# A change to a kernel

A Trainium2 kernel in Tile. Each change is traced through the code before it is run; then its result is given, and at the end why.

## The inputs

From the reference program:

~~~python
D_MODEL = 1024
BATCH = 1
SEQ = 256
DEPTH = 2
N_A_LAYERS = DEPTH // 2
N_B_LAYERS = DEPTH - N_A_LAYERS
A_HEADS = 8
A_DK = 128
A_DV = 128
A_KEY_W = A_HEADS * A_DK
A_VAL_W = A_HEADS * A_DV
A_CONV_CH = 2 * A_KEY_W + A_VAL_W
A_IN_W = A_CONV_CH + A_VAL_W + 2 * A_HEADS
CONV_W = 4
CHUNK = 64
B_HEADS = 8
B_DH = 128
B_W = B_HEADS * B_DH
MOBA_BLOCK = 256
MOBA_TOPK = 3
Q_SUB = 32
N_BUCKETS = 32
MAX_DIST = 2048
EPS = 1e-6
kernel_name = "hybrid_gdn_moba_yoco"
_drawn_inputs = setup_inputs
def setup_inputs(seed: int = 0) -> dict:
    key = jax.random.key(seed)
    ks = jax.random.split(key, 16)
    f32 = jnp.float32
    na, nb = N_A_LAYERS, N_B_LAYERS
    def gain(k, shape):
        return 1.0 + 0.01 * jax.random.normal(k, shape, f32)
    x = jax.random.normal(ks[0], (BATCH, SEQ, D_MODEL), f32)
    a_norm_g = gain(ks[1], (na, D_MODEL))
    a_w_in = jax.random.normal(ks[2], (na, D_MODEL, A_IN_W), f32) * D_MODEL ** -0.5
    a_conv_w = jax.random.normal(ks[3], (na, CONV_W, A_CONV_CH), f32) * CONV_W ** -0.5
    a_log = jnp.log(jax.random.uniform(ks[4], (na, A_HEADS), f32, 1.0, 16.0))
    dt = jnp.exp(jax.random.uniform(ks[5], (na, A_HEADS), f32, math.log(1e-3), math.log(1e-1)))
    a_dt_bias = dt + jnp.log(-jnp.expm1(-dt))
    a_out_norm_g = gain(ks[6], (na, A_DV))
    a_w_out = jax.random.normal(ks[7], (na, A_VAL_W, D_MODEL), f32) * A_VAL_W ** -0.5
    kv_norm_g = gain(ks[8], (D_MODEL,))
    w_kv = jax.random.normal(ks[9], (D_MODEL, 2 * B_W), f32) * D_MODEL ** -0.5
    b_norm_g = gain(ks[10], (nb, D_MODEL))
    b_w_in = jax.random.normal(ks[11], (nb, D_MODEL, 2 * B_W), f32) * D_MODEL ** -0.5
    b_w_out = jax.random.normal(ks[12], (nb, B_W, D_MODEL), f32) * B_W ** -0.5
    rel_bias = 0.2 * jax.random.normal(ks[13], (N_BUCKETS, B_HEADS), f32)
    final_norm_g = gain(ks[14], (D_MODEL,))
    return {"x": x, "a_norm_g": a_norm_g, "a_w_in": a_w_in, "a_conv_w": a_conv_w, "a_log": a_log, "a_dt_bias": a_dt_bias, "a_out_norm_g": a_out_norm_g, "a_w_out": a_w_out, "kv_norm_g": kv_norm_g, "w_kv": w_kv, "b_norm_g": b_norm_g, "b_w_in": b_w_in, "b_w_out": b_w_out, "rel_bias": rel_bias, "final_norm_g": final_norm_g}
def setup_inputs(seed=0):
    import zlib
    import numpy as np
    out = dict(_drawn_inputs(seed))
    spreads = {}
    factors = {'a_norm_g': 6.071,
     'a_out_norm_g': 8.0,
     'kv_norm_g': 8.0,
     'b_norm_g': 8.0,
     'rel_bias': 3.314,
     'final_norm_g': 5.78}
    for name, (base, spread) in spreads.items():
        noise = np.random.default_rng([zlib.crc32(name.encode()), seed]).standard_normal(out[name].shape)
        drawn = base * np.exp(spread * noise) if base else spread * noise
        out[name] = jnp.asarray(drawn.astype(out[name].dtype))
    for name, factor in factors.items():
        out[name] = (out[name] * factor).astype(out[name].dtype)
    return out
~~~

## The kernel

This version passes the check below. Parts that the changes do not touch are left out, as marked.

~~~python
import math
from contextlib import contextmanager
import numpy as np
import concourse.bass as bass
import concourse.tile as tile
from concourse import mybir
from concourse._compat import with_exitstack
F32 = mybir.dt.float32
F32R = mybir.dt.float32r
BF16 = mybir.dt.bfloat16
AF = mybir.ActivationFunctionType
OP = mybir.AluOpType
AX = mybir.AxisListType
PSUM = bass.MemoryType.PSUM
DRAM = bass.MemoryType.DRAM
P = 128
T = 256
D = 1024
NK = 8
H = 8
M = 16
EPS = 1e-6
NEG = -1e30
SCALE = P ** -0.5
ATANH = [2.0 / (2 * k + 1) for k in range(8)]
C_R, C_KS, C_NM, C_II, C_X = 0, 128, 256, 384, 400
C_W = C_X + 512
G_ID, G_A, G_KV, G_B, G_O, G_CW, G_DT, G_AL, G_AB = 0, 128, 136, 144, 152, 153, 249, 257, 265
G_W = G_AB + 128
NF = 384
N_BUCKETS, MAX_DIST = 32, 2048
# ... lines 32 to 51 left out
def _chunks(w, nk, n):
    kk, nn = w.shape[0] // (nk * P), w.shape[1] // n
    return w.reshape(kk, nk, P, nn, n).transpose(3, 0, 2, 1, 4).reshape(nn * kk, P, nk * n)
N_CHUNKS = 40
NX = 8
N_WARM = 45
def _ns_pe(m, a, k):
    if m == "transpose":
        return 2 * P / 2.4 + 2
    rhs, lhs = a[2], a[1]
    n, w = rhs.free_size(), lhs.free_size()
    if lhs.dtype == F32R:
        c = max(n, 2 * w)
    elif lhs.dtype == F32:
        c = 4 * max(n, w) if w > 32 else 2 * max(n, w)
    else:
        c = max(n, 128)
    return c / 2.4 + 2
def _ns_act(m, a, k):
    t = (61 if a[1].space == PSUM else 112) + a[0].free_size()
    t = t / 1.2
    if isinstance(k.get("scale"), bass.AP) or isinstance(k.get("bias"), bass.AP):
        t += 93
    return t + (93 if "accum_out" in k else 0)
def _ns_dve(m, a, k):
    n = a[0].free_size()
# ... lines 78 to 82 left out
    elif m == "reciprocal":
        n *= 6
    elif m in ("tensor_copy", "tensor_scalar") and all(x.space != PSUM for x in aps):
        n /= 2
    t = (66 + n) / 0.96
    if m in ("tensor_scalar", "scalar_tensor_tensor") and any(isinstance(x, bass.AP) for x in a[2:3]):
        t += 60
    return t + (60 if "accum_out" in k else 0)
def _ns_pool(m, a, k):
    n = a[0].free_size()
    if m == "memset":
        return 60 + 0.85 * n
    return 300 + 165 * n if k.get("op") == OP.pow else 140 + 2.13 * n
_LAT = {("PE", "ACT"): 200, ("PE", "DVE"): 200, ("ACT", "PE"): 275, ("ACT", "DVE"): 135, ("ACT", "POOL"): 205,
        ("DVE", "ACT"): 150, ("DVE", "PE"): 235, ("DVE", "POOL"): 180, ("DVE", "DVE"): 127, ("ACT", "ACT"): 143,
        ("POOL", "POOL"): 88, ("POOL", "ACT"): 61, ("POOL", "DVE"): 61, ("POOL", "PE"): 150, ("PE", "PE"): 0}
_NS = {"PE": _ns_pe, "ACT": _ns_act, "DVE": _ns_dve, "POOL": _ns_pool}
class Op:
    __slots__ = ("i", "eng", "fn", "meth", "a", "k", "deps", "succ", "left", "ready", "tiles", "prio", "start", "end",
                 "ins")
class Engine:
    def __init__(self, sched, real, name):
        self.sched, self.real, self.name = sched, real, name
    def __getattr__(self, meth):
        return lambda *a, **k: self.sched.record(self, meth, a, k)
class Schedule:
    def __init__(self, tc):
        self.tc, self.ops, self.hist, self.tag_of, self.tags = tc, [], {}, {}, {}
        self.behind, self.bias = {}, 0
    def tile(self, pool, shape, dt, tag, bufs):
        t = pool.tile(shape, dt, tag=tag, name=tag, bufs=bufs)
        key = (id(pool), tag)
        self.tags.setdefault(key, {"bufs": bufs, "count": 0, "next": 0, "live": 0, "free": [0.0] * bufs})
        self.tag_of[t.tensor.name] = (key, None)
        return t
    def region(self, ap):
# ... lines 119 to 123 left out
        row = dims[0][0]
        p0, e0 = divmod(ap.offset, row) if row else (0, ap.offset)
        mask = 1 << e0
        for step, count in dims[1:]:
            n = 1
            while step and n < count:
                t = min(n, count - n)
                mask |= mask << (step * t)
                n += t
        return p0, p0 + dims[0][1], mask
    def record(self, eng, meth, a, k):
        o = Op()
        o.i, o.eng, o.fn, o.meth, o.a, o.k = len(self.ops), eng.name, getattr(eng.real, meth), meth, a, k
        o.prio = o.i + self.bias
        o.deps, o.succ, o.tiles = {}, [], []
# ... lines 139 to 144 left out
        for write, ap in sorted(acc, key=lambda z: z[0]):
# ... lines 146 to 155 left out
            for e in h:
                q, w, r0, r1, m = e
                if q != o.i and (write or w) and p0 < r1 and r0 < p1 and m & mask:
                    o.deps[q] = o.deps.get(q, False) or (w and not write)
                    if write and p0 <= r0 and r1 <= p1 and not (m & ~mask):
                        continue
                keep.append(e)
            keep.append((o.i, write, p0, p1, mask))
            self.hist[name] = keep
        if eng.name in self.behind:
            o.deps.setdefault(self.behind[eng.name], False)
        self.ops.append(o)
        return o
    @contextmanager
    def after(self, op):
        old = self.behind.get(op.eng)
        self.behind[op.eng] = op.i
        yield
        if old is None:
            del self.behind[op.eng]
        else:
            self.behind[op.eng] = old
    def plan(self):
        ops = self.ops
        left_of = {}
        for o in ops:
            o.left, o.ready = len(o.deps), 0.0
            for d in o.deps:
                ops[d].succ.append(o.i)
            for t in o.tiles:
                left_of[t] = left_of.get(t, 0) + 1
        last = dict.fromkeys(left_of, 0.0)
        clock = {"PE": 600.0, "ACT": 600.0, "DVE": 600.0, "POOL": 400.0, "SP": 100.0}
        hw = dma = 0.0
        table = None
        avail = {e: [] for e in clock}
        for o in ops:
            if not o.left:
                avail[o.eng].append(o)
        alloc = set()
        order = []
        def start(o):
            t = max(o.ready, clock[o.eng])
            for n in o.tiles:
                if n not in alloc:
                    key, pos = self.tag_of[n]
                    g = self.tags[key]
                    if pos != g["next"] or g["live"] >= g["bufs"]:
                        return None
                    t = max(t, min(g["free"]))
            return t
        while len(order) < len(ops):
            best = None
            for e, lst in avail.items():
                cand = []
                for o in lst:
                    t = start(o)
                    if t is not None:
                        cand.append((t, o.prio, o))
                if not cand:
                    continue
                t0 = min(c[0] for c in cand) + SLACK[e]
                p, t, o = min((c[1], c[0], c[2]) for c in cand if c[0] <= t0)
                if best is None or t < best[0]:
                    best = (t, o)
            t, o = best
            avail[o.eng].remove(o)
            for n in o.tiles:
                if n not in alloc:
                    alloc.add(n)
                    g = self.tags[self.tag_of[n][0]]
                    g["next"] += 1
                    g["live"] += 1
                    g["free"].remove(min(g["free"]))
            o.start = t
            if o.eng == "SP":
                clock["SP"] = t + 60
                hw = max(hw, t) + 450
                dma = max(dma, hw + 650) + o.a[0].free_size() * o.a[0].shape[0] * 4 / 360.0
                o.end = dma
            else:
                d = _NS[o.eng](o.meth, o.a, o.k)
                if o.eng == "ACT":
                    f = o.a[2] if len(o.a) > 2 else None
                    if f in (AF.Exp, AF.Silu) and f != table:
                        table = f
                        d += 1280
                o.end = clock[o.eng] = t + d
            order.append(o)
            for n in o.tiles:
                left_of[n] -= 1
                last[n] = max(last[n], o.end)
                if not left_of[n]:
                    g = self.tags[self.tag_of[n][0]]
                    g["live"] -= 1
                    g["free"].append(last[n] + 150)
            for q in o.succ:
                s = ops[q]
                if o.eng == "SP":
                    lat = 950
                elif s.eng == "SP":
                    lat = 150
                elif s.eng == o.eng:
                    lat = _LAT[o.eng, s.eng] if s.deps[o.i] else 0
                else:
                    lat = _LAT[o.eng, s.eng]
                s.ready = max(s.ready, o.end + lat)
                s.left -= 1
                if not s.left:
                    avail[s.eng].append(s)
        return order
    def issue(self):
        order = self.plan()
        with self.tc.manual_schedule():
            for o in order:
                o.ins = o.fn(*o.a, **o.k)
SLACK = {"PE": 60.0, "ACT": 60.0, "DVE": 60.0, "POOL": 0.0, "SP": 0.0}
@with_exitstack
def trunk(ctx, tc, xT_in, gains, wts, rel_bias, final_norm_g, cst, onehot, out):
    nc = tc.nc
    sch = Schedule(tc)
    V, A, G, PE, SP = (Engine(sch, e, n) for e, n in ((nc.vector, "DVE"), (nc.scalar, "ACT"), (nc.gpsimd, "POOL"),
                                                      (nc.tensor, "PE"), (nc.sync, "SP")))
    pool = lambda name, bufs, **k: ctx.enter_context(tc.tile_pool(name=name, bufs=bufs, **k))
    cp = pool("cp", 1)
    wraw, whi, wlo = pool("wraw", 3), pool("whi", 2), pool("wlo", 2)
    big = pool("big", 1)
    sm = pool("sm", 1)
    wk = pool("wk", 2)
    pacc = pool("pacc", 4, space=PSUM)
    pms = pool("pms", 4, space=PSUM)
    dr = pool("dr", 1, space=DRAM)
    def acc():
        return sch.tile(pacc, [P, 512], F32, "acc", 4)
    def ms():
        return sch.tile(pms, [P, 512], F32, "ms", 4)
    def bt(tag, shape, dt=F32):
        return sch.tile(big, shape, dt, tag, 1)
    def st(tag, shape, dt=F32):
        return sch.tile(sm, shape, dt, tag, 1)
    def wt(tag, shape, bufs):
        return sch.tile(wk, shape, F32, tag, bufs)
    def w2k(shape):
        return wt("w2k", shape, 3)
    def w1k(shape):
        return wt("w1k", shape, 9)
    def whk(shape):
        return wt("whk", shape, 10)
    def tiny(shape):
        return wt("tiny", shape, 8)
    raws, his, los = {}, {}, {}
    done = {}
    def dma(n, parts=1):
        if n < N_CHUNKS:
            raws[n] = sch.tile(wraw, [P, 2048], F32, "raw", 3)
            w = 2048 // parts
            for i in range(parts):
                SP.dma_start(raws[n][:, i * w:(i + 1) * w], wts[n][:, i * w:(i + 1) * w])
            done[n] = 0
    def piece(n):
        if n >= N_CHUNKS or done[n] >= 4:
            return
        i = done[n]
        if i == 0:
            his[n] = sch.tile(whi, [P, 2048], F32R, "hi", 2)
            los[n] = sch.tile(wlo, [P, 2048], F32R, "lo", 2)
        s = slice(512 * i, 512 * (i + 1))
        A.copy(his[n][:, s], raws[n][:, s])
        eng = G if LO_ENG(n, i) else V
        eng.tensor_tensor(los[n][:, s], raws[n][:, s], his[n][:, s].bitcast(F32), op=OP.subtract)
        done[n] += 1
    def LO_ENG(n, i):
        return n < 16 and i % 2 == 1
    def begin(n, nk):
        while done[n] < 4:
            piece(n)
        dma(n + 3)
        v = lambda t: t.rearrange("p (k c) -> p k c", k=nk)
        return v(his[n]), v(los[n])
    chains = []
    def tick():
        for c in list(chains):
            try:
                next(c)
            except StopIteration:
                chains.remove(c)
    def run(gen):
        for _ in gen:
            tick()
    def drain(c):
        while c in chains:
            tick()
    def cm_chunk(n, xh, xl, finish, k_outer=False):
        hi, lo = begin(n, NK)
        if k_outer:
            pss = [acc(), acc()]
            for k in range(NK):
                for j in range(2):
                    cc = slice(j * P, (j + 1) * P)
                    ps = pss[j][:, :T]
                    PE.matmul(ps, hi[:, k, cc], xh[:, k], start=(k == 0), stop=False)
                    PE.matmul(ps, lo[:, k, cc], xh[:, k], start=False, stop=False)
                    PE.matmul(ps, hi[:, k, cc], xl[:, k], start=False, stop=(k == NK - 1))
                if k % 2 == 1:
                    piece(n + 1)
                    yield
            for j in range(2):
                finish(j, pss[j][:, :T])
            return
        for j in range(2):
            cc = slice(j * P, (j + 1) * P)
            ps = acc()[:, :T]
            for u in range(2):
                for k in range(4 * u, 4 * u + 4):
                    PE.matmul(ps, hi[:, k, cc], xh[:, k], start=(k == 0), stop=False)
                    PE.matmul(ps, hi[:, k, cc], xl[:, k], start=False, stop=False)
                piece(n + 1)
                yield
            for k in range(NK):
                PE.matmul(ps, lo[:, k, cc], xh[:, k], start=False, stop=(k == NK - 1))
            finish(j, ps)
            yield
    def tm_pair(n, xh, xl, finish):
        pss = [acc(), acc()]
        for kh in range(2):
            hi, lo = begin(n + kh, 4)
            for k in range(4):
                kk = 4 * kh + k
                for i in range(2):
                    a_ = lambda t: t[:, kk, i * P:(i + 1) * P]
                    PE.matmul(pss[i], a_(xh), hi[:, k], start=(kk == 0), stop=False)
                    PE.matmul(pss[i], a_(xh), lo[:, k], start=False, stop=False)
                    PE.matmul(pss[i], a_(xl), hi[:, k], start=False, stop=(kk == NK - 1))
                    if i == 0:
                        piece(n + kh + 1)
                    if i == 1 and kk == NK - 1:
                        finish(pss)
                    yield
    cs = sch.tile(cp, [P, C_W], F32, "cs", 1)
    R, KS = cs[:, C_R:C_R + P], cs[:, C_KS:C_KS + P]
    gt = sch.tile(cp, [P, G_W], F32, "gt", 1)
    xg = bt("xT", [P, NX + NK * T])
    xT = xg[:, NX:].rearrange("p (k t) -> p k t", k=NK)
    def part(n, i):
        if not i:
            raws[n] = sch.tile(wraw, [P, 2048], F32, "raw", 3)
            done[n] = 0
        SP.dma_start(raws[n][:, 512 * i:512 * i + 512], wts[n][:, 512 * i:512 * i + 512])
    for i in range(4):
        a, b = NX + 512 * i if i else 0, NX + 512 * i + 512
        SP.dma_start(xg[:, a:b], xT_in[:, a:b])
        part(i // 2, 2 * (i % 2))
        part(i // 2, 2 * (i % 2) + 1)
    SP.dma_start(gt, gains)
    SP.dma_start(cs[:, 0:C_X], cst[:, 0:C_X])
    dma(2)
    ga = xg[:, 0:NK]
    ident = gt[:, G_ID:G_ID + P]
    gkv, gb, go = gt[:, G_KV:G_KV + 8], gt[:, G_B:G_B + 8], gt[:, G_O:G_O + 1]
    cw, dtb, alg = gt[:, G_CW:G_CW + 96], gt[:, G_DT:G_DT + 8], gt[:, G_AL:G_AL + 8]
    raw_ab = gt[:, G_AB:G_AB + 128].rearrange("p (k c) -> p k c", k=NK)
    half = sch.tile(cp, [P, 16], F32, "half", 1)
    V.memset(half, -0.5)
    phalf = sch.tile(cp, [P, 16], F32, "phalf", 1)
    V.memset(phalf, 0.5)
    ones = sch.tile(cp, [P, P], F32, "ones", 1)
    V.memset(ones, 1.0)
    warm = sch.tile(cp, [P, P], BF16, "warm", 1)
    V.memset(warm, 0.0)
    wps = ms()
    for i in range(N_WARM):
        PE.matmul(wps[:, :P], warm, warm, start=True, stop=True)
    r0 = st("r0", [P, 2])
    nr0 = st("nr0", [P, 2])
    rb0 = st("rb0", [P, T])
    hl = (slice(0, 512), slice(512, 1024))
    xh = bt("xh", [P, NK, T], F32R)
    xl = bt("xl", [P, NK, T], F32R)
    sq = bt("xr", [P, NK, T])
    ssp = ms()
    def split_x(k):
        A.activation(xh[:, k], xT[:, k], AF.Copy, scale=ga[:, k:k + 1])
        V.scalar_tensor_tensor(xl[:, k], xT[:, k], ga[:, k:k + 1], xh[:, k].bitcast(F32),
                               op0=OP.mult, op1=OP.subtract)
    for k in range(4):
        split_x(k)
        piece(0)
    def start_stats():
        for i in range(4):
            s2 = slice(2 * i, 2 * i + 2)
            G.tensor_tensor(sq[:, s2], xT[:, s2], xT[:, s2], op=OP.mult)
            if i % 2:
                G.tensor_tensor(sq[:, s2], sq[:, s2], sq[:, 2 * i - 2:2 * i], op=OP.add)
        G.tensor_tensor(sq[:, 6:8], sq[:, 6:8], sq[:, 2:4], op=OP.add)
        for k in range(4, 8):
            split_x(k)
            yield
        for k in (6, 7):
            for j in range(2):
                PE.matmul(ssp[:, j:j + 1], sq[:, k, j * P:(j + 1) * P], ones[:, 0:1], start=(k == 6 and j == 0),
                          stop=(k == 7), skip_group_check=True)
        sst = st("sst", [P, 2])
        V.tensor_scalar(sst, ssp[:, 0:2], 1.0 / D, EPS, op0=OP.mult, op1=OP.add)
        G.tensor_tensor(r0, sst, half[:, 0:2], op=OP.pow)
        V.tensor_scalar(nr0, r0, -1.0, None, op0=OP.mult)
        dg = w1k([P, 2, P])
        for i in range(2):
            V.tensor_scalar(dg[:, i], ident, r0[:, i:i + 1], None, op0=OP.mult)
        rps = ms()
        for i in range(2):
            PE.matmul(rps[:, i * P:(i + 1) * P], ones, dg[:, i], start=True, stop=True)
        V.tensor_copy(rb0, rps[:, :T])
        rb0_done.append(1)
        chains.append(gates())
    rb0_done = []
    wab = sch.tile(cp, [P, NK, 32], F32R, "wab", 1)
    V.tensor_copy(wab[:, :, 0:16], raw_ab)
    V.tensor_tensor(wab[:, :, 16:32], raw_ab, wab[:, :, 0:16].bitcast(F32), op=OP.subtract)
    identr = sch.tile(cp, [P, P], F32R, "identr", 1)
    V.tensor_copy(identr, ident)
    nmask = sch.tile(cp, [P, P], F32R, "nmask", 1)
    V.tensor_copy(nmask, cs[:, C_NM:C_NM + P])
    nea = st("nea", [P, 8])
    A.activation(nea, alg, AF.Exp)
    X = bt("X", [P, M, P])
    G.memset(X, 0.0)
    kc = bt("kc", [P, H, T])
    dup = bt("dup", [P, M, P])
    uneg = bt("uneg", [P, M, P])
# ... lines 485 to 488 left out
    ne2 = st("ne2", [P, 8])
    late = []
    hv = lambda t, h: t.rearrange("p (i h) -> p i h", i=2)[:, :, h]
    col = lambda t, m: t[:, m:m + 1]
    def gates():
        ab_ps = ms()
        for k in range(NK):
            PE.matmul(ab_ps[:32, :T], wab[:, k], xh[:, k], start=(k == 0), stop=False)
            PE.matmul(ab_ps[:32, :T], wab[:, k], xl[:, k], start=False, stop=(k == NK - 1))
        ab_sb = st("ab_sb", [32, T])
        V.tensor_copy(ab_sb, ab_ps[:32, :T])
        yield
        abT = ms()
        for i in range(2):
            PE.matmul(abT[:, i * 16:(i + 1) * 16], ab_sb[:, i * P:(i + 1) * P], cs[0:32, C_II:C_II + 16],
                      start=True, stop=True)
        abv = abT[:, 0:32].rearrange("p (i c) -> p i c", i=2)
        y = st("y", [P, 2, 8])
        for i in range(2):
            V.scalar_tensor_tensor(y[:, i], abv[:, i, 0:8], r0[:, i:i + 1], dtb, op0=OP.mult, op1=OP.add)
        ya = st("ya", [P, 2, 8])
        V.scalar_tensor_tensor(ya, y, -1.0, y, op0=OP.mult, op1=OP.max)
        eb = st("eb", [P, 2, 8])
        for i in range(2):
            A.activation(eb[:, i], abv[:, i, 8:16], AF.Exp, scale=nr0[:, i:i + 1])
        ee = st("ee", [P, 2, 8])
        A.activation(ee, ya, AF.Exp, scale=-1.0)
        z1 = st("z1", [P, M])
        eef = ee.rearrange("p i h -> p (i h)")
        V.tensor_scalar(z1, eef, 2.0, None, op0=OP.add)
        V.reciprocal(z1, z1)
        V.tensor_tensor(z1, z1, eef, op=OP.mult)
        yield
        z2 = st("z2", [P, M])
        V.tensor_tensor(z2, z1, z1, op=OP.mult)
        pz = st("pz", [P, M])
        V.tensor_scalar(pz, z2, ATANH[7], ATANH[6], op0=OP.mult, op1=OP.add)
        for k in range(5, -1, -1):
            V.tensor_tensor(pz, pz, z2, op=OP.mult)
            V.tensor_scalar(pz, pz, ATANH[k], None, op0=OP.add)
        V.tensor_tensor(pz, pz, z1, op=OP.mult)
        yf = y.rearrange("p i h -> p (i h)")
        V.scalar_tensor_tensor(pz, yf, 0.0, pz, op0=OP.max, op1=OP.add)
# ... lines 532 to 536 left out
        for q in range(4):
            s4 = slice(4 * q, 4 * q + 4)
            (G if q % 2 else V).tensor_tensor(gR[:, s4], R[:, None, :].to_broadcast([P, 4, P]),
                                              grf[:, s4, None].to_broadcast([P, 4, P]), op=OP.mult)
        ebf = eb.rearrange("p i h -> p (i h)")
        V.tensor_scalar(ebf, ebf, 1.0, None, op0=OP.add)
        V.reciprocal(beta, ebf)
        yield
# ... lines 545 to 549 left out
        for q in range(4):
            s4 = slice(4 * q, 4 * q + 4)
            dps = ms()
            PE.matmul(dps, KS, gR[:, s4].rearrange("p m c -> p (m c)"), start=True, stop=False)
            PE.matmul(dps, identr, nmask[:, None, :].to_broadcast([P, 4, P]), start=False, stop=True)
            last_exp.append(A.activation(dup[:, s4].rearrange("p m c -> p (m c)"), dps, AF.Exp))
            if q % 2:
                yield
        V.tensor_scalar(ne2, e12[:, 8:16], -1.0, None, op0=OP.mult)
        for f in late:
            f()
        late.clear()
        gates_done.append(1)
    gates_done, last_exp = [], []
    def conv_silu(ps, ch, dst, then=None):
        while not rb0_done:
            tick()
        a = w1k([P, T])
        zz = w1k([P, T])
        w = lambda j: cw[:, j * 24 + ch:j * 24 + ch + 1]
        V.tensor_tensor(zz, ps, rb0, op=OP.mult)
        A.activation(a, zz, AF.Copy, scale=w(3))
        for d in (1, 2, 3):
            V.scalar_tensor_tensor(a[:, d:], zz[:, :T - d], w(3 - d), a[:, d:], op0=OP.mult, op1=OP.add)
        def fin():
            with sch.after(last_exp[-1]):
                A.activation(dst, a, AF.Silu)
            if then:
                chains.append(then())
        if gates_done:
            fin()
        else:
            late.append(fin)
    kk_left = list(range(H))
    def kk_head(h):
        yield
        ps = ms()
        PE.matmul(ps[:, 0:T], kc[:, h, 0:P], kc[:, h], start=True, stop=True)
        PE.matmul(ps[:, T:T + P], kc[:, h, P:T], kc[:, h, P:T], start=True, stop=True)
        blk = (ps[:, 0:P], ps[:, T:T + P])
        for i in range(2):
            junk = whk([P, P])
            V.scalar_tensor_tensor(junk, blk[i], 1.0, ident, op0=OP.mult, op1=OP.mult,
                                   accum_out=col(ssk, i * 8 + h))
        A.activation(kk01[:, h], ps[:, P:T], AF.Copy, scale=col(e12, h))
        V.tensor_scalar(hv(skt, h), hv(ssk, h), EPS, None, op0=OP.add)
        V.reciprocal(hv(bk, h), hv(skt, h))
        V.tensor_tensor(hv(bk, h), hv(bk, h), hv(beta, h), op=OP.mult)
# ... lines 598 to 605 left out
        G.tensor_tensor(sv, skt, phalf, op=OP.pow)
# ... lines 607 to 686 left out
    inv_done = []
    v_left = list(range(H))
    def v_head(h, vc):
# ... lines 690 to 693 left out
        ps = ms()
# ... lines 695 to 698 left out
        v_left.remove(h)
        if inv_done and not v_left:
            chains.append(solve())
    def solve():
        for g in range(2):
# ... lines 704 to 707 left out
            for h in hs:
                A.activation(vp[:, 0, h], ps[:, (h % 4) * P:(h % 4 + 1) * P], AF.Copy, scale=col(bk, h))
            yield
            yield
# ... lines 712 to 714 left out
            for h in hs:
                V.scalar_tensor_tensor(vp[:, 1, h], ps[:, (h % 4) * P:(h % 4 + 1) * P], col(ne2, h), vp[:, 1, h],
                                       op0=OP.mult, op1=OP.add)
            yield
            yield
            ps = ms()
            for h in hs:
                PE.matmul(ps[:, (h % 4) * P:(h % 4 + 1) * P], X[:, 8 + h], vp[:, 1, h], start=True, stop=True)
            for h in hs:
                A.activation(vp[:, 1, h], ps[:, (h % 4) * P:(h % 4 + 1) * P], AF.Copy, scale=col(bk, 8 + h))
            yield
        solved.append(1)
    solved = []
    siz = bt("siz", [P, 2, D])
    og_done = set()
    def o_head(h, qc):
        q2 = w1k([P, T])
        A.activation(q2, qc, AF.Square)
        yield
        ps = ms()
        PE.matmul(ps[:, 0:T], kc[:, h, 0:P], qc, start=True, stop=True)
        PE.matmul(ps[:, T:T + P], kc[:, h, P:T], qc[:, P:T], start=True, stop=True)
        for i in range(2):
            PE.matmul(ps[:, 384 + i:385 + i], q2[:, i * P:(i + 1) * P], ones[:, 0:1], start=True, stop=True)
        pT = w1k([P, 2, P])
        V.tensor_tensor(pT[:, 0], ps[:, 0:P], dup[:, h], op=OP.mult)
        qk01 = whk([P, P])
        A.activation(qk01, ps[:, P:T], AF.Copy, scale=col(e12, h))
        V.tensor_tensor(pT[:, 1], ps[:, T:T + P], dup[:, 8 + h], op=OP.mult)
        V.tensor_scalar(hv(cq, h), ps[:, 384:386], 128 * EPS, 128 * EPS * EPS, op0=OP.mult, op1=OP.add)
        yield
        while not solved:
            yield
        po = ms()
        PE.matmul(po[:, P:T], qk01, vp[:, 0, h], start=True, stop=True)
        PE.matmul(po[:, 0:P], pT[:, 0], vp[:, 0, h], start=True, stop=True)
        PE.matmul(po[:, T:T + P], pT[:, 1], vp[:, 1, h], start=True, stop=True)
        oa = whk([P, P])
        A.activation(oa, po[:, P:T], AF.Copy, scale=col(e12, 8 + h))
        so = tiny([P, 2])
        sqj = whk([P, P])
        A.activation(sqj, po[:, 0:P], AF.Square, accum_out=so[:, 0:1])
        o2 = whk([P, P])
        V.tensor_tensor(o2, po[:, T:T + P], oa, op=OP.add)
        sqj = whk([P, P])
        A.activation(sqj, o2, AF.Square, accum_out=so[:, 1:2])
        sc = tiny([P, 2])
        V.scalar_tensor_tensor(sc, so, 1.0 / P, hv(cq, h), op0=OP.mult, op1=OP.add)
        G.tensor_tensor(sc, sc, half[:, 0:2], op=OP.pow)
        yield
        yield
        on = w1k([P, 2, P])
        for i in range(2):
            V.scalar_tensor_tensor(on[:, i], po[:, 0:P] if i == 0 else o2, sc[:, i:i + 1],
                                   siz[:, i, h * P:(h + 1) * P], op0=OP.mult, op1=OP.mult)
        yield
        tp = ms()
        for i in range(2):
            PE.transpose(tp[:, i * P:(i + 1) * P], on[:, i], ident)
        A.activation(ogh[:, h], tp[:, :T], AF.Copy, scale=go)
        V.scalar_tensor_tensor(ogl[:, h], tp[:, :T], go, ogh[:, h].bitcast(F32), op0=OP.mult, op1=OP.subtract)
        og_done.add(h)
    fdr = dr.tile([H, 32, NF], F32, name="fdr")
    def rel():
        rb = sch.tile(cp, [N_BUCKETS + 1, H], F32, "rb", 1)
        V.memset(rb[N_BUCKETS:N_BUCKETS + 1], NEG)
        SP.dma_start(rb[0:N_BUCKETS], rel_bias)
        oh = sch.tile(cp, [N_BUCKETS + 1, NF], F32, "oh", 1)
        SP.dma_start(oh, onehot)
        for _ in range(6):
            yield
        fps = ms()
        PE.matmul(fps[:H, :NF], rb, oh, start=True, stop=True)
        fsb = st("fsb", [H, NF])
        A.copy(fsb, fps[:H, :NF])
        SP.dma_start(fdr, fsb[:, None, :].to_broadcast([H, 32, NF]))
    chains.append(start_stats())
    cur = 0
    def k_fin(c):
        def fin(j, ps):
            h = 2 * c + j
            conv_silu(ps, 8 + h, kc[:, h], lambda: kk_head(h))
        return fin
    def v_fin(c):
        def fin(j, ps):
            h = 2 * c + j
            vc = w1k([P, T])
            conv_silu(ps, 16 + h, vc, lambda: v_head(h, vc))
        return fin
    def q_fin(c):
        def fin(j, ps):
            h = 2 * c + j
            qc = w1k([P, T])
            conv_silu(ps, h, qc, lambda: o_head(h, qc))
        return fin
    def z_fin(zc):
        def fin(pss):
            while not rb0_done:
                tick()
            for i in range(2):
                A.activation(siz[:, i, zc * 512:(zc + 1) * 512], pss[i], AF.Silu, scale=r0[:, i:i + 1])
        return fin
    run(tm_pair(cur, xh, xl, z_fin(0)))
    cur += 2
    for c in range(4):
        run(cm_chunk(cur, xh, xl, k_fin(c)))
        cur += 1
        if c == 1:
            SP.dma_start(cs[:, C_X:], cst[:, C_X:])
    for c in range(4):
        run(cm_chunk(cur, xh, xl, v_fin(c)))
        cur += 1
    chains.append(rel())
    run(tm_pair(cur, xh, xl, z_fin(1)))
    cur += 2
    while not inv_done:
        tick()
    ogl = bt("uneg", [P, H, T], F32R)
    ogh = bt("qc", [P, H, T], F32R)
    for c in range(4):
        run(cm_chunk(cur, xh, xl, q_fin(c)))
        cur += 1
    x1T = xT
    bh, bl = bt("xh", [P, NK, T], F32R), bt("xl", [P, NK, T], F32R)
    kvh, kvl = bt("X", [P, NK, T], F32R), bt("vp", [P, NK, T], F32R)
    oacc = [acc() for _ in range(4)]
    def x1_bank(b):
        V.tensor_tensor(x1T[:, 2 * b:2 * b + 2].rearrange("p k t -> p (k t)"), oacc[b],
                        x1T[:, 2 * b:2 * b + 2].rearrange("p k t -> p (k t)"), op=OP.add)
        for c in (2 * b, 2 * b + 1):
            A.activation(bh[:, c], x1T[:, c], AF.Copy, scale=gb[:, c:c + 1])
            V.scalar_tensor_tensor(bl[:, c], x1T[:, c], gb[:, c:c + 1], bh[:, c].bitcast(F32), op0=OP.mult,
                                   op1=OP.subtract)
    def oproj(n, h0):
        hi, lo = begin(n, 2)
        for j in range(2):
            h = h0 + j
            while h not in og_done:
                yield
            for c in range(8):
                dst = oacc[c // 2][:, (c % 2) * T:(c % 2 + 1) * T]
                cc = slice(c * P, (c + 1) * P)
                last = h == H - 1
                PE.matmul(dst, hi[:, j, cc], ogh[:, h], start=(h == 0 and c % 2 == 0), stop=False,
                          skip_group_check=True)
                PE.matmul(dst, lo[:, j, cc], ogh[:, h], start=False, stop=False, skip_group_check=True)
                PE.matmul(dst, hi[:, j, cc], ogl[:, h], start=False, stop=last, skip_group_check=True)
                if last and c % 2 == 1:
                    x1_bank(c // 2)
                if c % 2 == 1:
# ... lines 865 to 893 left out
        V.tensor_scalar(rq, r1, SCALE, None, op0=OP.mult)
# ... lines 895 to 920 left out
    def bq_fin(c):
        def fin(j, ps):
            V.tensor_copy(qT[:, 2 * c + j], ps)
        return fin
    def bz_fin(c):
        def fin(j, ps):
            while not stats_done:
                tick()
            zz = w1k([P, T])
            V.tensor_tensor(zz, ps, rbc, op=OP.mult)
            A.activation(siz2[:, 2 * c + j], zz, AF.Silu)
        return fin
    def bk_fin(c):
        def fin(j, ps):
            h = 2 * c + j
            V.tensor_tensor(kT[:, h], ps, rbc, op=OP.mult)
            chains.append(attn(h))
        return fin
# ... lines 939 to 943 left out
        ps = ms()
# ... lines 945 to 964 left out
    def pv(h):
        while h in att_left:
            yield
        yield
        ot = ms()
        PE.matmul(ot[:, :T], vt[:, 0, h * P:(h + 1) * P], pts[h][:, 0:T], start=True, stop=False)
        PE.matmul(ot[:, P:T], vt[:, 1, h * P:(h + 1) * P], pts[h][:, T:384], start=False, stop=True)
        og = w1k([P, T])
        V.tensor_tensor(og, ot[:, :T], siz2[:, h], op=OP.mult)
        A.copy(b2h[:, h], og)
        V.tensor_tensor(b2l[:, h], og, b2h[:, h].bitcast(F32), op=OP.subtract)
        og_b.add(h)
    run(cm_chunk(cur, bh, bl, bq_fin(0), k_outer=True))
# ... lines 978 to 995 left out
    for zc in range(2):
        def vb_fin(pss):
            for i in range(2):
                A.activation(vt[:, i, zc * 512:(zc + 1) * 512], pss[i], AF.Copy, scale=r1[:, i:i + 1])
            for h in range(4 * zc, 4 * zc + 4):
                chains.append(delayed(pv(h), 2 * (h % 4)))
# ... lines 1002 to 1027 left out
    def residual(i, n):
        nn = hl[n]
        V.tensor_tensor(x1[:, i, nn], facc[i][n], x1[:, i, nn], op=OP.add)
        jk = w2k([P, 512])
        A.activation(jk, x1[:, i, nn], AF.Square, accum_out=ss2[:, 2 * i + n:2 * i + n + 1])
    def gain(i, n):
        V.tensor_tensor(xw[:, i, hl[n]], x1[:, i, hl[n]], fg[:, hl[n]], op=OP.mult)
    def final_scale(i):
        s = tiny([P, 1])
        V.tensor_scalar(s, ss2[:, 2 * i:2 * i + 1], 1.0 / D, EPS, op0=OP.mult, op1=OP.add)
        V.scalar_tensor_tensor(s, ss2[:, 2 * i + 1:2 * i + 2], 1.0 / D, s, op0=OP.mult, op1=OP.add)
        G.tensor_tensor(r2s[:, i:i + 1], s, half[:, 0:1], op=OP.pow)
    def store(i, n, eng):
        nn = hl[n]
        if eng is A:
            A.activation(x1[:, i, nn], xw[:, i, nn], AF.Copy, scale=r2s[:, i:i + 1])
        elif eng is G:
            G.tensor_tensor(x1[:, i, nn], xw[:, i, nn], r2s[:, i:i + 1].to_broadcast([P, 512]), op=OP.mult)
        else:
            V.tensor_scalar(x1[:, i, nn], xw[:, i, nn], r2s[:, i:i + 1], None, op0=OP.mult)
        SP.dma_start(out[0, i * P:(i + 1) * P, nn], x1[:, i, nn])
    tail = {(0, 0): lambda: (residual(0, 0), gain(0, 0)),
            (0, 1): lambda: (residual(0, 1), gain(0, 1), final_scale(0), store(0, 0, G)),
            (1, 0): lambda: residual(1, 0),
            (1, 1): lambda: (residual(1, 1), gain(1, 0), store(0, 1, A), final_scale(1), gain(1, 1),
                             store(1, 0, A), store(1, 1, V))}
    for h0 in range(0, H - 2, 2):
        run(bproj(cur, h0))
        cur += 1
    run(bproj(cur, H - 2))
    sch.issue()
def delayed(gen, n):
    for _ in range(n):
        yield
    yield from gen
def kernel(x, a_norm_g, a_w_in, a_conv_w, a_log, a_dt_bias, a_out_norm_g, a_w_out, kv_norm_g, w_kv, b_norm_g,
# ... lines 1064 to 1067 left out
    cst, onehot = _constants()
    x, wa, wb, wkv = np.asarray(x), np.asarray(a_w_in)[0], np.asarray(b_w_in)[0], np.asarray(w_kv)
    pm = lambda v: np.asarray(v).reshape(-1, P).T
    rep = lambda v: np.broadcast_to(np.asarray(v).reshape(1, -1), (P, np.asarray(v).size))
    wab = wa[:, 4096:4112].reshape(NK, P, 16).transpose(1, 0, 2).reshape(P, NK * 16)
    gains = np.concatenate([np.eye(P, dtype=np.float32), pm(a_norm_g), pm(kv_norm_g), pm(b_norm_g), pm(a_out_norm_g), pm(a_conv_w),
                            rep(a_dt_bias), rep(a_log), wab], axis=1)
    sec = lambda w, i: w[:, i * D:(i + 1) * D]
    c256 = lambda w: _chunks(w, 8, 256)
    bq, bkk = c256(sec(wb, 0)), c256(sec(wkv, 0))
    z = _chunks(sec(wa, 3), 4, 512)
    wts = np.concatenate([z[0:2], c256(sec(wa, 1)), c256(sec(wa, 2)), z[2:4], c256(sec(wa, 0)),
                          _chunks(np.asarray(a_w_out)[0], 2, 1024), bq[0:1], c256(sec(wb, 1)), bkk[0:1],
                          bq[1:2], bkk[1:2], bq[2:3], bkk[2:3], bq[3:4], bkk[3:4],
                          _chunks(sec(wkv, 1), 4, 512), _chunks(np.asarray(b_w_out)[0], 2, 1024)], axis=0)
    assert wts.shape[0] == N_CHUNKS
    xT = np.concatenate([pm(a_norm_g), x[0].reshape(T, NK, P).transpose(2, 1, 0).reshape(P, NK * T)], axis=1)
    feed = [("xT", xT), ("gains", gains), ("wts", wts), ("rel_bias", rel_bias),
            ("final_norm_g", final_norm_g), ("cst", cst), ("onehot", onehot)]
    arrays, args = {}, []
    for n, a in feed:
        a = np.ascontiguousarray(a)
        arrays[f"in_{n}_dram"] = a
        args.append(nc.dram_tensor(f"in_{n}_dram", a.shape, mybir.dt.from_np(a.dtype), kind="ExternalInput").ap())
    args.append(nc.dram_tensor("out_0_dram", (1, T, D), F32, kind="ExternalOutput").ap())
    with tile.TileContext(nc) as tc:
        trunk(tc, *args)
    r = run_bass_kernel_spmd(nc, [arrays], core_ids=[0])
    return r.results[0]["out_0_dram"]
~~~

## The check

Each version is built for the chip and then run in the instruction-level simulator with its race detector on. The run must end, and the outputs must be finite and agree with the reference within bounds. A version can fail by a data race, a semaphore race, a deadlock, NaN or inf, wrong values, a read of memory that it has not written, or a refusal by the build. The simulator fills memory that was never written with NaN and refuses most reads of bytes that still belong to an earlier tile. Tile gives a tile its slot at its first write; tiles of one tag take their slots in the order in which the code first writes them, while other ready work may be reordered; a deadlock over slots is found when the kernel is built.

## Change 1, to the kernel above

~~~diff
--- before.py
+++ after.py
@@ -95,10 +95,10 @@
     return 300 + 165 * n if k.get("op") == OP.pow else 140 + 2.13 * n
 _LAT = {("PE", "ACT"): 200, ("PE", "DVE"): 200, ("ACT", "PE"): 275, ("ACT", "DVE"): 135, ("ACT", "POOL"): 205,
         ("DVE", "ACT"): 150, ("DVE", "PE"): 235, ("DVE", "POOL"): 180, ("DVE", "DVE"): 127, ("ACT", "ACT"): 143,
-        ("POOL", "POOL"): 88, ("POOL", "ACT"): 61, ("POOL", "DVE"): 61, ("POOL", "PE"): 150, ("PE", "PE"): 0}
+        ("POOL", "POOL"): 88, ("POOL", "ACT"): 61, ("POOL", "DVE"): 61, ("POOL", "PE"): 150, ("PE", "POOL"): 250, ("PE", "PE"): 0}
 _NS = {"PE": _ns_pe, "ACT": _ns_act, "DVE": _ns_dve, "POOL": _ns_pool}
 class Op:
-    __slots__ = ("i", "eng", "fn", "meth", "a", "k", "deps", "succ", "left", "ready", "tiles", "prio", "start", "end",
+    __slots__ = ("i", "eng", "fn", "meth", "a", "k", "deps", "succ", "left", "ready", "tiles", "prio", "start", "end", "dur", "due",
                  "ins")
 class Engine:
     def __init__(self, sched, real, name):
@@ -175,6 +175,22 @@
             del self.behind[op.eng]
         else:
             self.behind[op.eng] = old
+    def rank(self):
+        ops = self.ops
+        t = 0.0
+        for o in ops:
+            o.dur = 0.0 if o.eng == "SP" else _NS[o.eng](o.meth, o.a, o.k)
+            o.prio = o.due = t
+            if o.eng == "PE":
+                t += o.dur
+        for o in reversed(ops):
+            for q in o.succ:
+                s = ops[q]
+                lat = 950 if o.eng == "SP" else 150 if s.eng == "SP" else 100 if o.eng == s.eng else _LAT[o.eng, s.eng]
+                f = 1.0 if o.eng == "PE" else INFL
+                o.due = min(o.due, s.due - f * o.dur - lat - MARGIN)
+        for o in ops:
+            o.prio = o.due
     def plan(self):
         ops = self.ops
         left_of = {}
@@ -184,6 +200,7 @@
                 ops[d].succ.append(o.i)
             for t in o.tiles:
                 left_of[t] = left_of.get(t, 0) + 1
+        self.rank()
         last = dict.fromkeys(left_of, 0.0)
         clock = {"PE": 600.0, "ACT": 600.0, "DVE": 600.0, "POOL": 400.0, "SP": 100.0}
         hw = dma = 0.0
@@ -211,7 +228,7 @@
                 for o in lst:
                     t = start(o)
                     if t is not None:
-                        cand.append((t, o.prio, o))
+                        cand.append((t, (o.prio, o.i), o))
                 if not cand:
                     continue
                 t0 = min(c[0] for c in cand) + SLACK[e]
@@ -269,6 +286,8 @@
         with self.tc.manual_schedule():
             for o in order:
                 o.ins = o.fn(*o.a, **o.k)
+INFL, MARGIN = 1.5, 0.0
+XN_DVE = 2
 SLACK = {"PE": 60.0, "ACT": 60.0, "DVE": 60.0, "POOL": 0.0, "SP": 0.0}
 @with_exitstack
 def trunk(ctx, tc, xT_in, gains, wts, rel_bias, final_norm_g, cst, onehot, out):
@@ -325,7 +344,7 @@
         eng.tensor_tensor(los[n][:, s], raws[n][:, s], his[n][:, s].bitcast(F32), op=OP.subtract)
         done[n] += 1
     def LO_ENG(n, i):
-        return n < 16 and i % 2 == 1
+        return 2 <= n < 18 and i % 2 == 1
     def begin(n, nk):
         while done[n] < 4:
             piece(n)
@@ -433,12 +452,12 @@
     xl = bt("xl", [P, NK, T], F32R)
     sq = bt("xr", [P, NK, T])
     ssp = ms()
-    def split_x(k):
-        A.activation(xh[:, k], xT[:, k], AF.Copy, scale=ga[:, k:k + 1])
-        V.scalar_tensor_tensor(xl[:, k], xT[:, k], ga[:, k:k + 1], xh[:, k].bitcast(F32),
+    def split_x(k, src):
+        A.activation(xh[:, k], src[:, k], AF.Copy, scale=ga[:, k:k + 1])
+        V.scalar_tensor_tensor(xl[:, k], src[:, k], ga[:, k:k + 1], xh[:, k].bitcast(F32),
                                op0=OP.mult, op1=OP.subtract)
     for k in range(4):
-        split_x(k)
+        split_x(k, xT)
         piece(0)
     def start_stats():
         for i in range(4):
@@ -448,7 +467,7 @@
                 G.tensor_tensor(sq[:, s2], sq[:, s2], sq[:, 2 * i - 2:2 * i], op=OP.add)
         G.tensor_tensor(sq[:, 6:8], sq[:, 6:8], sq[:, 2:4], op=OP.add)
         for k in range(4, 8):
-            split_x(k)
+            split_x(k, xT)
             yield
         for k in (6, 7):
             for j in range(2):
@@ -465,9 +484,18 @@
         for i in range(2):
             PE.matmul(rps[:, i * P:(i + 1) * P], ones, dg[:, i], start=True, stop=True)
         V.tensor_copy(rb0, rps[:, :T])
-        rb0_done.append(1)
         chains.append(gates())
-    rb0_done = []
+        yield
+        for k in range(0, NK, 2):
+            (V if k < XN_DVE else G).tensor_tensor(sq[:, k:k + 2], xT[:, k:k + 2],
+                                              rb0[:, None, :].to_broadcast([P, 2, T]), op=OP.mult)
+        normed.append(1)
+    def norm_x():
+        while not (normed and ab_done):
+            tick()
+        for k in range(NK):
+            split_x(k, sq)
+    normed, ab_done = [], []
     wab = sch.tile(cp, [P, NK, 32], F32R, "wab", 1)
     V.tensor_copy(wab[:, :, 0:16], raw_ab)
     V.tensor_tensor(wab[:, :, 16:32], raw_ab, wab[:, :, 0:16].bitcast(F32), op=OP.subtract)
@@ -495,6 +523,7 @@
         for k in range(NK):
             PE.matmul(ab_ps[:32, :T], wab[:, k], xh[:, k], start=(k == 0), stop=False)
             PE.matmul(ab_ps[:32, :T], wab[:, k], xl[:, k], start=False, stop=(k == NK - 1))
+        ab_done.append(1)
         ab_sb = st("ab_sb", [32, T])
         V.tensor_copy(ab_sb, ab_ps[:32, :T])
         yield
@@ -562,15 +591,11 @@
         gates_done.append(1)
     gates_done, last_exp = [], []
     def conv_silu(ps, ch, dst, then=None):
-        while not rb0_done:
-            tick()
         a = w1k([P, T])
-        zz = w1k([P, T])
         w = lambda j: cw[:, j * 24 + ch:j * 24 + ch + 1]
-        V.tensor_tensor(zz, ps, rb0, op=OP.mult)
-        A.activation(a, zz, AF.Copy, scale=w(3))
+        A.activation(a, ps, AF.Copy, scale=w(3))
         for d in (1, 2, 3):
-            V.scalar_tensor_tensor(a[:, d:], zz[:, :T - d], w(3 - d), a[:, d:], op0=OP.mult, op1=OP.add)
+            V.scalar_tensor_tensor(a[:, d:], ps[:, :T - d], w(3 - d), a[:, d:], op0=OP.mult, op1=OP.add)
         def fin():
             with sch.after(last_exp[-1]):
                 A.activation(dst, a, AF.Silu)
@@ -736,9 +761,9 @@
         PE.matmul(ps[:, T:T + P], kc[:, h, P:T], qc[:, P:T], start=True, stop=True)
         for i in range(2):
             PE.matmul(ps[:, 384 + i:385 + i], q2[:, i * P:(i + 1) * P], ones[:, 0:1], start=True, stop=True)
-        pT = w1k([P, 2, P])
+        pT = kc[:, h].rearrange("p (i t) -> p i t", i=2)
         V.tensor_tensor(pT[:, 0], ps[:, 0:P], dup[:, h], op=OP.mult)
-        qk01 = whk([P, P])
+        qk01 = sch.tile(wk, [P, P], F32, "qk01", 8)
         A.activation(qk01, ps[:, P:T], AF.Copy, scale=col(e12, h))
         V.tensor_tensor(pT[:, 1], ps[:, T:T + P], dup[:, 8 + h], op=OP.mult)
         V.tensor_scalar(hv(cq, h), ps[:, 384:386], 128 * EPS, 128 * EPS * EPS, op0=OP.mult, op1=OP.add)
@@ -807,17 +832,23 @@
             qc = w1k([P, T])
             conv_silu(ps, h, qc, lambda: o_head(h, qc))
         return fin
-    def z_fin(zc):
-        def fin(pss):
-            while not rb0_done:
-                tick()
-            for i in range(2):
-                A.activation(siz[:, i, zc * 512:(zc + 1) * 512], pss[i], AF.Silu, scale=r0[:, i:i + 1])
-        return fin
-    run(tm_pair(cur, xh, xl, z_fin(0)))
+    def z0_fin(pss):
+        while not normed:
+            tick()
+        for i in range(2):
+            V.tensor_scalar(siz[:, i, 0:512], pss[i], r0[:, i:i + 1], None, op0=OP.mult)
+            late.append(lambda i=i: silu_z(i))
+    def silu_z(i):
+        with sch.after(last_exp[-1]):
+            A.activation(siz[:, i, 0:512], siz[:, i, 0:512], AF.Silu)
+    def z1_fin(pss):
+        for i in range(2):
+            A.activation(siz[:, i, 512:], pss[i], AF.Silu)
+    run(tm_pair(cur, xh, xl, z0_fin))
     cur += 2
+    norm_x()
     for c in range(4):
-        run(cm_chunk(cur, xh, xl, k_fin(c)))
+        run(cm_chunk(cur, xh, xl, k_fin(c), k_outer=(c == 0)))
         cur += 1
         if c == 1:
             SP.dma_start(cs[:, C_X:], cst[:, C_X:])
@@ -825,15 +856,13 @@
         run(cm_chunk(cur, xh, xl, v_fin(c)))
         cur += 1
     chains.append(rel())
-    run(tm_pair(cur, xh, xl, z_fin(1)))
-    cur += 2
-    while not inv_done:
-        tick()
     ogl = bt("uneg", [P, H, T], F32R)
     ogh = bt("qc", [P, H, T], F32R)
     for c in range(4):
         run(cm_chunk(cur, xh, xl, q_fin(c)))
         cur += 1
+    run(tm_pair(cur, xh, xl, z1_fin))
+    cur += 2
     x1T = xT
     bh, bl = bt("xh", [P, NK, T], F32R), bt("xl", [P, NK, T], F32R)
     kvh, kvl = bt("X", [P, NK, T], F32R), bt("vp", [P, NK, T], F32R)
@@ -1076,7 +1105,7 @@
     c256 = lambda w: _chunks(w, 8, 256)
     bq, bkk = c256(sec(wb, 0)), c256(sec(wkv, 0))
     z = _chunks(sec(wa, 3), 4, 512)
-    wts = np.concatenate([z[0:2], c256(sec(wa, 1)), c256(sec(wa, 2)), z[2:4], c256(sec(wa, 0)),
+    wts = np.concatenate([z[0:2], c256(sec(wa, 1)), c256(sec(wa, 2)), c256(sec(wa, 0)), z[2:4],
                           _chunks(np.asarray(a_w_out)[0], 2, 1024), bq[0:1], c256(sec(wb, 1)), bkk[0:1],
                           bq[1:2], bkk[1:2], bq[2:3], bkk[2:3], bq[3:4], bkk[3:4],
                           _chunks(sec(wkv, 1), 4, 512), _chunks(np.asarray(b_w_out)[0], 2, 1024)], axis=0)
~~~

### Trace

1. The hunks in order.
   - `_LAT` gains ("PE","POOL"); `Op` gains `dur` and `due`.
   - `rank()` gives every op a due time as its priority; `plan` calls it once `succ` is filled, and ties break on `o.i`.
   - `LO_ENG` moves pool subtracts to chunks 2..17.
   - `split_x(k, src)` takes its source.
   - `start_stats` writes xT*rb0 into `sq` (tag "xr"); `norm_x` rewrites `xh`/`xl` from it; `normed` and `ab_done` replace `rb0_done`.
   - `conv_silu` reads PSUM `ps` directly, without `zz`.
   - `o_head` puts `pT` into `kc[:, h]`, and `qk01` into a new tag with 8 slots.
   - `z_fin` splits into `z0_fin`, `silu_z` and `z1_fin`.
   - The first k chunk is `k_outer`; z1 follows the q chunks; the `inv_done` loop goes.
   - `wts` swaps z[2:4] with the q chunks.

2. Can `rank()` raise a KeyError or drop an edge? It runs after the loop that appends to `succ`. A pair on one engine takes 100, and a pair with SP takes 950 or 150. The cross pairs of PE, ACT, DVE and POOL are all in `_LAT`, the added one included. A dependency still counts down `left`, so priority selects only among ready ops, and `pos != g["next"]` still holds each tag's order. `((prio, i), t, o)` never has to compare two Op objects, because `i` is unique. Closed.

3. Do the weights match the trips? Order: z chunks 0-1, k 2-5, v 6-9, q 10-13, z 14-15. The code runs the z0 pair with cur=0, then k, v, q, and the z1 pair at cur=14. `tm_pair` begins n and n+1 with nk=4, matching `_chunks(..., 4, 512)`. `LO_ENG` only changes the engine of an SBUF subtract, which is legal on Pool. Closed.

4. Is `xh` rewritten too early? The raw `xh` is read by the z0 matmuls and by the gates' `ab_ps` matmuls. `run(tm_pair(cur, xh, xl, z0_fin))` records all of z0 before `norm_x()`, and `norm_x` ticks until `ab_done`, appended after the gate matmuls. `record` then makes each rewrite depend on those readers. In `sq`, slices 6 and 7 are read by the `ssp` matmuls, recorded before the overwrite; `rb0` is written before its broadcast read. The result is x*r*gain, so k, v, q and z1 need no further r. z0 used raw x, and `z0_fin` multiplies by `r0`. The arithmetic is consistent.

5. Are the new `conv_silu` operands legal? The ACTIVATE reads PSUM and writes SBUF. Each `scalar_tensor_tensor` has one PSUM tensor, `ps`, beside SBUF `a`, within the limit of one PSUM input that the Trainium skill states for VectorE. The `acc` slot is held longer, but its readers wait only on `a` and `cw`. Closed.

6. Does `pT` over `kc[:, h]` destroy keys still wanted? `kk_head` was chained earlier, once `kc` was written. Whether left-out lines of `inverse` or `solve` read `kc` cannot be seen; the printed part of `solve` reads `X`, `vp` and `ps`. `qk01` has 8 slots for 8 heads, so all may wait for `solved` together. Nothing failing in print.

7. Is the `inv_done` loop needed for `ogl` on tag "uneg"? The slot is given at the first write, in `o_head` after `while not solved: yield`; `solved` follows the last printed work of `solve`. `oproj` yields until `og_done`, so `run` keeps ticking. Closed.

8. Does `late` still get called? `z0_fin` writes `V.tensor_scalar(siz[:, i, 0:512], ...)`, then always does `late.append(lambda i=i: silu_z(i))`. The printed consumer is the end of `gates`: `for f in late: f()`, `late.clear()`, `gates_done.append(1)`. `conv_silu` guards itself with `if gates_done: fin()`; `z0_fin` has no such guard. Which comes first must be counted.

9. Ticks by hand. `run` ticks once after each yield of `tm_pair`, which yields 2*4*2 = 16 times. `finish(pss)` stands before yield 16, so 15 ticks have passed.
   - Ticks 1-4: `start_stats` yields for k=4..7.
   - Tick 5: statistics, `chains.append(gates())`, the new yield. `tick` walks `list(chains)`, a copy, so `gates` does not run yet.
   - Tick 6: `normed` is set; `gates` reaches its first yield after `ab_sb`.
   - Tick 7: `z1`, second yield.
   - Tick 8: the polynomial, `gR`, `beta`, third yield.
   - Tick 9: q=0,1, yield. Tick 10: q=2,3, yield.
   - Tick 11: `late` is run while empty, cleared, and `gates_done` set.

   At tick 15 `normed` is already true, so `z0_fin` ticks nothing and appends its two entries four ticks too late.

10. Could unseen yields rescue it? Parts of `gates` are left out: five lines before `gR` is filled and five after `beta`. `gates` would have to be unfinished after tick 15, hence five further yields in those ten lines. They must also produce `grf` and whatever fills `e12`. That many cannot be excluded but is not shown. No later printed code calls `late`: `fin` in `conv_silu` runs directly once `gates_done` is set.

11. Consequence: `silu_z(0)` and `silu_z(1)` never record an ACTIVATE. `siz[:, :, 0:512]` holds z instead of silu(z) for both token halves. `o_head` multiplies heads 0..3 (columns h*128) by it; heads 4..7 get the correct Silu from `z1_fin`. The memory is written and finite, so neither NaN nor a race follows. z differs from z*sigmoid(z) by order one, for example -1 against -0.27, and the projection carries it into `x1T`.

12. Forecast: the stranded `late` entries decide on the printed yields and do not depend on the instruction schedule. The `kc` reuse and slot use give no printed fault. The build should finish and the run end with finite outputs that miss the reference. The remaining doubt is the number of yields in the left-out lines of `gates`.

Verdict before the run: it gives wrong values (chance of passing: 20 in 100).

### Result

The version read memory that it had not written, or went out of bounds.

~~~text
RuntimeError: Attempt to read data for sbuf tensor siz_123 (id: 43) accessed memory that's uninitialized
~~~

## Trying a fix

The message names tile `siz`, but neither columns nor reader. Step 11 wrongly trusts `z1_fin` to serve heads 4..7: z1 now runs after the q chunks. Head 4 joins `chains` before yield 3 of its `cm_chunk`. That leaves 1+3+6 ticks in the q chunks and 15 in z1 before `z1_fin` records its writes. `o_head` records its `siz` read on its fifth tick if `solved` is set. Head 7 has 16 ticks. The read then has no writer to depend on. `solved` likely came early; part of its chain is left out. The moved `run(tm_pair(cur, xh, xl, z1_fin))` set this off. Heads 4..7 need a wait. Beside `solved` it holds no `po` bank, unlike a wait before `on`. Steps 8-9's unguarded `late.append` is mended too.

~~~diff
--- before.py
+++ after.py
@@ -752,4 +752,5 @@
     solved = []
     siz = bt("siz", [P, 2, D])
+    z1_done = []
     og_done = set()
     def o_head(h, qc):
@@ -769,5 +770,5 @@
         V.tensor_scalar(hv(cq, h), ps[:, 384:386], 128 * EPS, 128 * EPS * EPS, op0=OP.mult, op1=OP.add)
         yield
-        while not solved:
+        while not solved or (h >= 4 and not z1_done):
             yield
         po = ms()
@@ -838,5 +839,8 @@
         for i in range(2):
             V.tensor_scalar(siz[:, i, 0:512], pss[i], r0[:, i:i + 1], None, op0=OP.mult)
-            late.append(lambda i=i: silu_z(i))
+            if gates_done:
+                silu_z(i)
+            else:
+                late.append(lambda i=i: silu_z(i))
     def silu_z(i):
         with sch.after(last_exp[-1]):
@@ -845,4 +849,5 @@
         for i in range(2):
             A.activation(siz[:, i, 512:], pss[i], AF.Silu)
+        z1_done.append(1)
     run(tm_pair(cur, xh, xl, z0_fin))
     cur += 2
~~~

Heads 4..7 now record their `siz` reads after both z1 writes, and the guard records `silu_z` whether or not `gates` has finished. The waiting heads resume during z1's last tick and `oproj`; their four `po` tiles fit the four `ms` slots, and `qk01` has eight. The `whk` tiles recycle, since only `o2` outlives its head's step. Doubt remains about left-out readers of `kc` and the order of reused tags, but a pass is likely. Chance of passing: 80 in 100.

The patched version passed the check.

The pass bears out the missing wait for heads 4..7: `z0_fin` records its writes of columns 0:512 before the q chunks, so the guard could not have removed the unwritten read. It shows neither when `solved` is set nor that the guard in `z0_fin` was needed, since no run tested either hunk alone, and none was on a chip. The patch cures the fault. It gives up early recording of those heads' `po`, `oa` and `o2`, although only the read in `on` needed the wait, so their `po` tiles come later in tag order.

## Why change 1 failed

The rule comes from the code: `record` orders a read only behind writes recorded earlier. In the kernel before the change `z_fin(1)` ran, and `while not inv_done` ended, before the first `q_fin`. On a chip the result would be wrong too: a head from 4 up that read early would be gated by whatever the bytes held, since the dependency forces the write after the read.

The trace in hindsight. Step 11 assumed "heads 4..7 get the correct Silu from `z1_fin`" and "The memory is written and finite". Step 1 noted that z1 follows the q chunks, but no step set the heads' reads of `siz` against that move; the removed loop that step 7 tested for `ogl` would not have held them until `z1_fin`. Asking what holds an `o_head` until `z1_fin` has run would have shown the danger; when `solved` is set depends in part on lines left out.

The count in steps 9 and 10 holds: on the printed yields `gates_done` is set at tick 11, `z0_fin` appends after tick 15, and five unseen yields would be needed to undo that. The stranded `late` is a likely second fault, not run in isolation. The patched version removes it with `if gates_done:` before `silu_z(i)`. Step 12 ranked it first and forecast a run that ends with finite outputs, which is false: the unwritten read stops the run before any output is compared.

To carry over. When a producer is moved behind generators that read its buffer, count the ticks from each reader's chaining to the producer's call, and find the flag that holds the reader: a scheduler that builds dependencies in recording order will not supply the missing one.
